# A change to a kernel

A Trainium2 kernel in Tile for eight cores. Each change is traced through the code before it is run; then its result is given, and at the end why.

## The inputs

From the reference program:

~~~python
D_MODEL = 2048
BATCH = 1
SEQ = 256
DEPTH = 1
HEAD_DIM = 128
A_HEADS = 4
A_WIDTH = A_HEADS * HEAD_DIM
A_BLOCK = 256
A_TOPK = 3
A_QCHUNK = 32
RPE_BUCKETS = 32
RPE_MAX_DIST = 128
B_HEADS = 4
B_DK = 128
B_DV = 256
B_KWIDTH = B_HEADS * B_DK
B_VWIDTH = B_HEADS * B_DV
B_LOWRANK = 16
B_GATE_NORM = 16.0
B_CHUNK = 64
C_GROUPS = 4
C_GROUP_DIM = 128
C_WIDTH = C_GROUPS * C_GROUP_DIM
C_CHUNK = 128
N_BRANCH = 3
D_FF = 4 * D_MODEL
EPS = 1e-6
NEG_INF = -1e30
IN_WIDTHS = (A_WIDTH, A_WIDTH, A_WIDTH, B_KWIDTH, B_KWIDTH, B_VWIDTH, B_VWIDTH, B_LOWRANK, C_WIDTH, C_WIDTH, D_MODEL, D_MODEL, D_MODEL)
IN_WIDTH = sum(IN_WIDTHS)
kernel_name = "hybrid_moba_gla_gmlp_block"
_first_inputs = setup_float32
_narrow_inputs = setup_float32
~~~

The reference program's inputs, by name, type and shape, before any split over the cores:

~~~text
x: bfloat16 [1, 256, 2048]
rpe_table: bfloat16 [32, 4]
norm1_g: bfloat16 [1, 2048]
w_in: bfloat16 [1, 2048, 11792]
q_norm_g: bfloat16 [1, 128]
k_norm_g: bfloat16 [1, 128]
gla_lr_w: bfloat16 [1, 16, 512]
gla_lr_b: bfloat16 [1, 512]
gla_out_g: bfloat16 [1, 256]
sg_ln_g: bfloat16 [1, 512]
sg_ln_b: bfloat16 [1, 512]
sg_w: bfloat16 [1, 4, 128, 128]
sg_b: bfloat16 [1, 4, 128]
w_br_a: bfloat16 [1, 512, 2048]
w_br_b: bfloat16 [1, 1024, 2048]
w_br_c: bfloat16 [1, 512, 2048]
w_o: bfloat16 [1, 2048, 2048]
norm2_g: bfloat16 [1, 2048]
w_ff1: bfloat16 [1, 2048, 8192]
w_ff2: bfloat16 [1, 8192, 2048]
~~~

## The kernel

This version passes the check below. Parts that the changes do not touch are left out, as marked.

~~~python
import contextlib
import math
import numpy as np
import concourse.bass as bass
from concourse import mybir
BF = mybir.dt.bfloat16
F32 = mybir.dt.float32
ACT = mybir.ActivationFunctionType
OP = mybir.AluOpType
AX = mybir.AxisListType
EPS = 1e-6
NEG = -1e30
GROUP = [list(range(8))]
C8 = ("core_a", "core_b", "hbm")
def input_shard_spec():
    return {
        "w_br_a": (None, None, C8),
        "w_br_b": (None, None, C8),
        "w_br_c": (None, None, C8),
        "w_o": (None, None, C8),
        "norm2_g": (None, C8),
        "w_ff1": (None, None, C8),
        "w_ff2": (None, None, C8),
    }
def _bias_basis():
    j = np.arange(512)
    dist = 255 - j
    n = np.maximum(dist, 0)
    nf = np.maximum(n, 1).astype(np.float32)
    large = 16 + (np.log(nf / np.float32(16)) / np.float32(math.log(8.0)) * np.float32(16)).astype(np.int32)
    large = np.minimum(large, 31)
    bucket = np.where(n < 16, n, large)
    basis = np.zeros((33, 512), np.float32)
    valid = dist >= 0
    basis[bucket[valid], j[valid]] = 1.0
    basis[32, ~valid] = NEG
    return basis
def kernel(tc, ins, outs):
# ... lines 39 to 41 left out
    spid = nc.sync.partition_id()
    w_in = ins["w_in"][0].rearrange("(k p) c -> p k c", p=128)
    c_ident = nc.inline_tensor(np.eye(128, dtype=np.float32), name="c_ident")
    c_basis = nc.inline_tensor(_bias_basis(), name="c_basis")
    s = np.arange(128)[:, None]
    t = np.arange(128)[None, :]
    gmask = ((s <= t) & (s // 64 == t // 64)).astype(np.float32)
    cmask = (s <= t).astype(np.float32)
    c_gmask = nc.inline_tensor(gmask, name="c_gmask")
    c_cmask = nc.inline_tensor(cmask, name="c_cmask")
    scr = nc.dram_tensor("bias_scr", [2, 128, 512], BF)
    with contextlib.ExitStack() as st:
        K = st.enter_context(tc.sbuf_pool(name="keep", bufs=1))
        PG = st.enter_context(tc.psum_pool(name="pg", bufs=2))
        PT = st.enter_context(tc.psum_pool(name="pt", bufs=2))
        PM = st.enter_context(tc.psum_pool(name="pm", bufs=4))
        def mmt(w=512):
            return PM.tile([128, 512], F32, name="mm")
        def gt_():
            return PG.tile([128, 512], F32, name="gg")
        def trt():
            return PT.tile([128, 8, 128], BF, name="tr")
        wbr = K.tile([128, 16, 256], BF, name="wbr")
        wo = K.tile([128, 16, 256], BF, name="wo")
        w1 = K.tile([128, 16, 1024], BF, name="w1")
        w2 = K.tile([128, 64, 256], BF, name="w2")
        gth = K.tile([128, 6, 256], BF, name="gth")
        ypay = K.tile([128, 512], BF, name="ypay")
        yall = K.tile([128, 8, 512], BF, name="yall")
        mpay = K.tile([128, 512], BF, name="mpay")
        mall = K.tile([128, 8, 512], BF, name="mall")
        hpay = K.tile([128, 512], BF, name="hpay")
        hall = K.tile([128, 8, 512], BF, name="hall")
        xo = K.tile([128, 2, 256], BF, name="xo")
        xoT = K.tile([128, 2, 256], F32, name="xoT")
        g2 = K.tile([128, 2], F32, name="g2")
        g2h = K.tile([128, 2], F32, name="g2h")
        hrow = K.tile([128, 2, 256], F32, name="hrow")
        ssq = K.tile([128, 2], F32, name="ssq")
        ident = K.tile([128, 128], BF, name="ident")
        identf = K.tile([128, 128], F32, name="identf")
        mhalf = K.tile([128, 2], F32, name="mhalf")
        nc.vector.memset(mhalf[:], -0.5)
        def rsq(ap):
            nc.gpsimd.tensor_tensor(out=ap, in0=ap, in1=mhalf[:, 0:ap.shape[1]], op=OP.pow)
        with tc.collective(replica_groups=GROUP, shared_outs=[yall[:], mall[:], hall[:]], sems=3) as cc:
            with tc.sbuf_pool(name="early", bufs=1) as E:
                pre = contextlib.ExitStack()
                X = pre.enter_context(tc.sbuf_pool(name="pre", bufs=1))
                x = X.tile([128, 2, 2048], BF, name="x")
                g1 = X.tile([128, 2048], BF, name="g1")
                xT = E.tile([128, 16, 256], BF, name="xT")
                wbuf = E.tile([128, 16, 1024], BF, name="wbuf")
                wg = E.tile([128, 3, 16, 256], BF, name="wg")
                rstd = E.tile([128, 2], F32, name="rstd")
                rbc = E.tile([128, 256], F32, name="rbc")
                xv = ins["x"][0].rearrange("(t p) d -> p t d", p=128)
                for i in range(2):
                    nc.sync.dma_start(out=x[:, i, :], in_=xv[:, i, :])
                nc.gpsimd.dma_start(out=identf[:], in_=c_ident[:, :])
                nc.scalar.dma_start(out=g1[:], in_=ins["norm1_g"][0:1, :].to_broadcast([128, 2048]))
                nc.vector.tensor_copy(ident[:], identf[:])
                ss = E.tile([128, 2], F32, name="ss")
                rb = E.tile([128, 2, 128], F32, name="rb")
                for i in range(2):
                    nc.scalar.activation(out=w2[:, 56:64, :].rearrange("p a b -> p (a b)"), in_=x[:, i, :], func=ACT.Square, accum_out=ss[:, i:i + 1])
                    xg = X.tile([128, 2048], BF, name=f"xg{i}")
                    nc.vector.tensor_tensor(out=xg[:], in0=x[:, i, :], in1=g1[:], op=OP.mult)
                    for b in range(2):
# ... lines 111 to 114 left out
                        if b == 0:
                            nc.vector.tensor_copy(xT[:, 0:8, i * 128:(i + 1) * 128], ps[:])
                        else:
                            nc.scalar.copy(xT[:, 8:16, i * 128:(i + 1) * 128], ps[:])
# ... lines 119 to 126 left out
                def gates():
                    for gi in range(3):
                        off = 5648 + 2048 * gi
                        nc.sync.dma_start(out=wg[:, gi], in_=w_in[:, :, bass.ds(spid * 256 + off, 256)])
                    for gi in range(3):
                        for j in range(2):
                            ps = gt_()
                            for k in range(16):
                                nc.tensor.matmul(ps[:, 0:256], lhsT=wg[:, gi, k, j * 128:(j + 1) * 128], rhs=xT[:, k, :], start=(k == 0), stop=(k == 15))
                            gl = E.tile([128, 256], F32, name="gl", bufs=2)
                            nc.vector.tensor_tensor(out=gl[:], in0=ps[:, 0:256], in1=rbc[:], op=OP.mult)
                            nc.scalar.activation(out=gth[:, gi * 2 + j, :], in_=gl[:], func=ACT.Tanh, scale=0.5)
                def load_wbr():
                    nc.sync.dma_start(out=wbr[:, 0:4], in_=ins["w_br_a"][0].rearrange("(k p) c -> p k c", p=128))
                    nc.sync.dma_start(out=wbr[:, 4:12], in_=ins["w_br_b"][0].rearrange("(k p) c -> p k c", p=128))
                    nc.sync.dma_start(out=wbr[:, 12:16], in_=ins["w_br_c"][0].rearrange("(k p) c -> p k c", p=128))
                def arm_b(A):
                    h = spid // 2
# ... lines 145 to 147 left out
                    nc.sync.dma_start(out=wlr, in_=w_in[:, :, 4608:4624])
                    nc.sync.dma_start(out=wk, in_=w_in[:, :, bass.ds(h * 128 + 2048, 128)])
                    nc.sync.dma_start(out=wq, in_=w_in[:, :, bass.ds(h * 128 + 1536, 128)])
                    nc.sync.dma_start(out=wv, in_=w_in[:, :, bass.ds(h * 256 + 2560, 256)])
                    nc.sync.dma_start(out=wr, in_=w_in[:, :, bass.ds(h * 256 + 3584, 256)])
                    lrw = A.tile([16, 128], BF, name="lrw")
                    nc.sync.dma_start(out=lrw[:], in_=ins["gla_lr_w"][0][:, bass.ds(h * 128, 128)])
                    lrb16 = A.tile([128, 1], BF, name="lrb16")
                    nc.sync.dma_start(out=lrb16[:], in_=ins["gla_lr_b"][0, bass.ds(h * 128, 128)].rearrange("(p o) -> p o", o=1))
                    ong = A.tile([128, 256], BF, name="ong")
                    nc.scalar.dma_start(out=ong[:], in_=ins["gla_out_g"][0:1, :].to_broadcast([128, 256]))
                    gm = A.tile([128, 128], F32, name="gm")
                    nc.scalar.dma_start(out=gm[:], in_=c_gmask[:, :])
                    gmi = A.tile([128, 128], mybir.dt.uint32, name="gmi")
                    nc.vector.tensor_copy(gmi[:], gm[:])
                    lrb = A.tile([128, 1], F32, name="lrb")
                    nc.vector.tensor_copy(lrb[:], lrb16[:])
                    rmask = A.tile([128, 4, 64], F32, name="rmask")
                    nc.gpsimd.memset(rmask[:], 1.0)
                    nc.gpsimd.memset(rmask[:, :, 0:1], 0.0)
                    qz = A.tile([128, 3, 128], BF, name="qz")
                    nc.gpsimd.memset(qz[:], 0.0)
                    a_sb = A.tile([128, 2, 128], BF, name="a_sb")
# ... lines 171 to 174 left out
                    lrT = A.tile([16, 256], BF, name="lrT")
# ... lines 176 to 181 left out
                    az = A.tile([128, 256], F32, name="az")
                    mz = A.tile([128, 256], F32, name="mz")
# ... lines 184 to 188 left out
                    bc = A.tile([128, 256], F32, name="bc")
                    nc.vector.tensor_tensor_scan(out=bc[:], data0=rmask[:].rearrange("p a b -> p (a b)"), data1=mz[:], initial=0.0, op0=OP.mult, op1=OP.add)
                    ep = A.tile([128, 256], F32, name="ep")
                    en = A.tile([128, 256], F32, name="en")
                    ed = A.tile([128, 256], F32, name="ed")
# ... lines 194 to 198 left out
                    epr = A.tile([128, 256], F32, name="epr")
# ... lines 200 to 202 left out
                    kinv = A.tile([128, 256], BF, name="kinv")
                    kend = A.tile([128, 256], BF, name="kend")
                    qd = A.tile([128, 256], BF, name="qd")
# ... lines 206 to 217 left out
                    kes = A.tile([128, 2, 128], BF, name="kes")
# ... lines 219 to 224 left out
                    v = A.tile([128, 2, 256], BF, name="v")
# ... lines 226 to 230 left out
                    S = []
                    for c in range(3):
# ... lines 233 to 235 left out
                        sc = A.tile([128, 256], BF, name=f"S{c}")
# ... lines 237 to 243 left out
                    rs = A.tile([128, 2, 256], F32, name="rs")
                    rl = A.tile([128, 2, 256], F32, name="rl")
                    hr = A.tile([128, 2], F32, name="hr")
# ... lines 247 to 254 left out
                    oss = A.tile([128, 2], F32, name="oss")
                    yb = A.tile([128, 2, 256], BF, name="yb")
                    for i in range(2):
# ... lines 258 to 264 left out
                        oj = A.tile([128, 256], F32, name="oj")
# ... lines 266 to 273 left out
                def arm_a(A):
                    a = spid // 4
                    wq, wk, wv = wbuf[:, :, 0:256], wbuf[:, :, 256:512], wbuf[:, :, 512:768]
                    nc.sync.dma_start(out=wq, in_=w_in[:, :, bass.ds(a * 256, 256)])
                    nc.sync.dma_start(out=wk, in_=w_in[:, :, bass.ds(a * 256 + 512, 256)])
                    nc.sync.dma_start(out=wv, in_=w_in[:, :, bass.ds(a * 256 + 1024, 256)])
                    tab = A.tile([33, 2], BF, name="tab")
                    nc.vector.memset(tab[:], 1.0)
                    nc.sync.dma_start(out=tab[0:32, :], in_=ins["rpe_table"][:, bass.ds(a * 2, 2)])
                    basis = A.tile([33, 512], BF, name="basis")
                    nc.gpsimd.dma_start(out=basis[:], in_=c_basis[:, :])
                    tabb = A.tile([33, 2, 128], BF, name="tabb")
                    nc.vector.tensor_copy(tabb[:], tab[:].rearrange("p (h o) -> p h o", o=1).to_broadcast([33, 2, 128]))
                    rrs = A.tile([128, 2, 512], BF, name="rrs")
# ... lines 288 to 292 left out
                    bias = A.tile([128, 2, 2, 256], BF, name="bias")
# ... lines 294 to 296 left out
                    qg16 = A.tile([128, 2], BF, name="qg16")
                    nc.scalar.dma_start(out=qg16[:, 0:1], in_=ins["q_norm_g"][0, :].rearrange("(p o) -> p o", o=1))
                    nc.scalar.dma_start(out=qg16[:, 1:2], in_=ins["k_norm_g"][0, :].rearrange("(p o) -> p o", o=1))
                    qkg = A.tile([128, 1], F32, name="qkg")
                    qgf = A.tile([128, 2], F32, name="qgf")
                    nc.vector.tensor_copy(qgf[:], qg16[:])
                    nc.vector.tensor_scalar(out=qkg[:], in0=qgf[:, 0:1], scalar1=qgf[:, 1:2], scalar2=128 ** -0.5, op0=OP.mult, op1=OP.mult)
                    r2 = A.tile([128, 2], F32, name="r2")
                    nc.vector.tensor_tensor(out=r2[:], in0=rstd[:], in1=rstd[:], op=OP.mult)
                    nc.vector.tensor_scalar(out=r2[:], in0=r2[:], scalar1=1.0 / 128, scalar2=None, op0=OP.mult)
                    qkT = A.tile([128, 2, 2, 256], BF, name="qkT")
                    qs = A.tile([128, 2, 4], F32, name="qs")
                    for qi, w in ((0, wq), (1, wk)):
                        pq = mmt()
                        for i in range(2):
                            for k in range(16):
                                nc.tensor.matmul(pq[:, i * 256:(i + 1) * 256], lhsT=xT[:, k, i * 128:(i + 1) * 128], rhs=w[:, k, :], start=(k == 0), stop=(k == 15))
                            for hh in range(2):
                                qj = A.tile([128, 128], F32, name="qj")
# ... lines 316 to 320 left out
                            qn = A.tile([128, 2, 128], BF, name="qn", bufs=2)
# ... lines 322 to 330 left out
                    v = A.tile([128, 2, 256], BF, name="va")
# ... lines 332 to 336 left out
                    pT = A.tile([128, 2, 3, 128], BF, name="pT")
                    for hh in range(2):
                        for i in range(2):
# ... lines 340 to 342 left out
                            sc = A.tile([128, 256], F32, name="sc", bufs=2)
                            mx = A.tile([128, 2], F32, name="mx", bufs=2)
                            nc.vector.tensor_tensor(out=sc[:, 0:n], in0=pc[:, 0:n], in1=bias[:, i, hh, 0:n], op=OP.add)
                            nc.vector.tensor_reduce(out=mx[:, 0:1], in_=sc[:, 0:n], axis=AX.X, op=OP.max, negate=True)
                            p = A.tile([128, 256], BF, name="p", bufs=2)
# ... lines 348 to 360 left out
                def arm_c(A):
                    half = pid // 4
                    wv, wu = wbuf[:, :, 0:512], wbuf[:, :, 512:1024]
                    for b in range(2):
                        nc.sync.dma_start(out=wv[:, 8 * b:8 * b + 8], in_=w_in[:, 8 * b:8 * b + 8, 5136:5648])
                    for b in range(2):
                        nc.sync.dma_start(out=wu[:, 8 * b:8 * b + 8], in_=w_in[:, 8 * b:8 * b + 8, 4624:5136])
                    xc = A.tile([128, 16, 128], BF, name="xc")
                    nc.vector.tensor_copy(xc[:], xT[:, :, bass.ds(half * 128, 128)])
                    rc = A.tile([128, 1], F32, name="rc")
                    nc.vector.tensor_copy(rc[:], rstd[:, bass.ds(half, 1)])
                    rbcc = A.tile([128, 128], F32, name="rbcc")
                    nc.vector.tensor_copy(rbcc[:], rbc[:, bass.ds(half * 128, 128)])
                    lng = A.tile([128, 512], BF, name="lng")
                    lnb = A.tile([128, 512], BF, name="lnb")
                    sgb = A.tile([128, 512], BF, name="sgb")
                    sgw = A.tile([128, 4, 128], BF, name="sgw")
                    nc.scalar.dma_start(out=lng[:], in_=ins["sg_ln_g"][0:1, :].to_broadcast([128, 512]))
                    nc.scalar.dma_start(out=lnb[:], in_=ins["sg_ln_b"][0:1, :].to_broadcast([128, 512]))
                    nc.scalar.dma_start(out=sgb[:], in_=ins["sg_b"].rearrange("o g t -> o (g t)").to_broadcast([128, 512]))
                    nc.scalar.dma_start(out=sgw[:], in_=ins["sg_w"][0].rearrange("g t s -> t g s"))
                    cm = A.tile([128, 128], F32, name="cm")
                    nc.gpsimd.dma_start(out=cm[:], in_=c_cmask[:, :])
                    cmi = A.tile([128, 128], mybir.dt.uint16, name="cmi")
                    nc.vector.tensor_copy(cmi[:], cm[:])
                    wT = A.tile([128, 4, 128], BF, name="wT")
                    nc.vector.memset(wT[:], 0.0)
                    pt = trt()
                    for g in range(4):
                        nc.tensor.transpose(pt[:, g, :], sgw[:, g, :], ident[:])
                    for g in range(4):
                        nc.vector.copy_predicated(out=wT[:, g, :], mask=cmi[:], data=pt[:, g, :])
                    pv = mmt()
                    for k in range(16):
                        nc.tensor.matmul(pv[:], lhsT=xc[:, k, :], rhs=wv[:, k, :], start=(k == 0), stop=(k == 15))
                    gv = A.tile([128, 512], F32, name="gv")
                    mu = A.tile([128, 4], F32, name="mu")
                    nc.scalar.activation(out=gv[:], in_=pv[:], func=ACT.Gelu_apprx_tanh, scale=rc[:], accum_out=mu[:, 0:1])
                    nc.vector.tensor_scalar(out=mu[:, 1:2], in0=mu[:, 0:1], scalar1=-1.0 / 512, scalar2=None, op0=OP.mult)
                    gj = A.tile([128, 512], F32, name="gj")
                    nc.scalar.activation(out=gj[:], in_=gv[:], func=ACT.Square, bias=mu[:, 1:2], accum_out=mu[:, 2:3])
                    nc.vector.tensor_scalar(out=mu[:, 2:3], in0=mu[:, 2:3], scalar1=1.0 / 512, scalar2=EPS, op0=OP.mult, op1=OP.add)
                    rsq(mu[:, 2:3])
                    nc.vector.tensor_scalar(out=gv[:], in0=gv[:], scalar1=mu[:, 1:2], scalar2=mu[:, 2:3], op0=OP.add, op1=OP.mult)
                    nc.vector.tensor_tensor(out=gv[:], in0=gv[:], in1=lng[:], op=OP.mult)
                    vl = A.tile([128, 512], BF, name="vl")
                    nc.vector.tensor_tensor(out=vl[:], in0=gv[:], in1=lnb[:], op=OP.add)
                    pu = mmt()
                    for g in range(4):
                        for k in range(16):
                            nc.tensor.matmul(pu[:, g * 128:(g + 1) * 128], lhsT=wu[:, k, g * 128:(g + 1) * 128], rhs=xc[:, k, :], start=(k == 0), stop=(k == 15))
                    ul = A.tile([128, 4, 128], F32, name="ul")
                    nc.vector.tensor_tensor(out=ul[:], in0=pu[:].rearrange("p (g t) -> p g t", g=4), in1=rbcc[:].rearrange("p (o t) -> p o t", o=1).to_broadcast([128, 4, 128]), op=OP.mult)
                    nc.scalar.activation(out=ul[:], in_=ul[:], func=ACT.Gelu_apprx_tanh)
                    pm = mmt()
                    for g in range(4):
                        nc.tensor.matmul(pm[:, g * 128:(g + 1) * 128], lhsT=vl[:, g * 128:(g + 1) * 128], rhs=wT[:, g, :], start=True, stop=True)
                    mx = A.tile([128, 512], F32, name="mxc")
                    nc.vector.tensor_tensor(out=mx[:], in0=pm[:], in1=sgb[:], op=OP.add)
                    nc.vector.tensor_tensor(out=ypay[:], in0=mx[:], in1=ul[:].rearrange("p g t -> p (g t)"), op=OP.mult)
                with tc.If(pid % 2 == 1) as odd:
                    with tc.If(pid % 4 == 1) as isa:
                        with tc.sbuf_pool(name="arma", bufs=1) as A:
# ... lines 424 to 426 left out
                    with isa.Else():
                        with tc.sbuf_pool(name="armc", bufs=1) as A:
# ... lines 429 to 431 left out
                with odd.Else():
                    with tc.sbuf_pool(name="armb", bufs=1) as A:
# ... lines 434 to 438 left out
            nc.sync.dma_start(out=wo[:], in_=ins["w_o"][0].rearrange("(k p) c -> p k c", p=128))
            nc.sync.dma_start(out=xo[:], in_=ins["x"][0].rearrange("(t p) d -> p t d", p=128)[:, :, bass.ds(spid * 256, 256)])
            g2b = K.tile([128, 2], BF, name="g2b")
            nc.sync.dma_start(out=g2b[:], in_=ins["norm2_g"][0, :].rearrange("(j p) -> p j", p=128))
            nc.vector.tensor_copy(g2[:], g2b[:])
# ... lines 444 to 450 left out
            w1v = ins["w_ff1"][0].rearrange("(k p) c -> p k c", p=128)
            for b in range(8):
                nc.sync.dma_start(out=w1[:, 2 * b:2 * b + 2], in_=w1v[:, 2 * b:2 * b + 2])
            w2v = ins["w_ff2"][0].rearrange("(r p) c -> p r c", p=128)
            for b in range(8):
                nc.sync.dma_start(out=w2[:, 8 * b:8 * b + 8], in_=w2v[:, 8 * b:8 * b + 8])
            def ya(i):
                return yall[:, 1 + 4 * (i // 2), (i % 2) * 256:(i % 2) * 256 + 256]
            def yb_(i):
                return yall[:, 2 * (i // 2), (i % 2) * 256:(i % 2) * 256 + 256]
            def yc(g):
                return yall[:, 3:8:4, g * 128:(g + 1) * 128]
            with tc.sbuf_pool(name="mid", bufs=1) as M:
                for j in range(2):
                    cols = slice(j * 128, (j + 1) * 128)
                    acc = None
                    for gi, src, base, n in ((0, ya, 0, 4), (2, yc, 12, 4), (1, yb_, 4, 8)):
# ... lines 468 to 473 left out
                        m = M.tile([128, 256], F32, name=f"m{gi}", bufs=2)
# ... lines 475 to 477 left out
                        else:
                            dst = mpay[:, j * 256:(j + 1) * 256] if gi == 1 else m[:]
                            nc.vector.tensor_tensor(out=dst, in0=acc[:], in1=m[:], op=OP.add)
                            acc = m
                inc = cc.remote_dma_broadcast_einops(mall[:], mpay[:], remote_sem=cc.sems[1], repeat="R p f -> S p R f")
                cc.wait_inc(cc.sems[1], inc, acquire=[mall[:]])
                for j in range(2):
                    ps = mmt()
                    for k in range(16):
                        nc.tensor.matmul(ps[:, 0:256], lhsT=wo[:, k, j * 128:(j + 1) * 128], rhs=mall[:, k // 2, (k % 2) * 256:(k % 2) * 256 + 256], start=(k == 0), stop=(k == 15))
                    nc.vector.scalar_tensor_tensor(out=hpay[:, j * 256:(j + 1) * 256], in0=ps[:, 0:256], scalar=g2h[:, j:j + 1], in1=xoT[:, j, :], op0=OP.mult, op1=OP.add)
                inc = cc.remote_dma_broadcast_einops(hall[:], hpay[:], remote_sem=cc.sems[2], repeat="R p f -> S p R f")
                cc.wait_inc(cc.sems[2], inc, acquire=[hall[:]])
                for i in range(2):
                    ps = mmt()
                    for k in range(16):
                        c0 = (k % 2) * 256 + i * 128
                        nc.tensor.matmul(ps[:, 0:256], lhsT=mall[:, k // 2, c0:c0 + 128], rhs=wo[:, k, :], start=(k == 0), stop=(k == 15))
                    nc.vector.scalar_tensor_tensor(out=hrow[:, i, :], in0=ps[:, 0:256], scalar=0.5, in1=xo[:, i, :], op0=OP.mult, op1=OP.add)
                    hj = M.tile([128, 256], F32, name="hj")
                    nc.scalar.activation(out=hj[:], in_=hrow[:, i, :], func=ACT.Square, accum_out=ssq[:, i:i + 1])
        with tc.sbuf_pool(name="late", bufs=1) as L:
            NP = 4
            apay = [L.tile([128, 516 if q == 0 else 512], BF, name=f"ap{q}") for q in range(NP)]
            aall = [L.tile([128, 8, 516 if q == 0 else 512], BF, name=f"aa{q}") for q in range(NP)]
            fpay = L.tile([128, 2, 256], BF, name="fpay")
            fall = [L.tile([128, 8, 256], BF, name=f"fall{i}") for i in range(2)]
            tot = L.tile([128, 2], F32, name="tot")
            with tc.collective(replica_groups=GROUP, shared_outs=[a[:] for a in aall] + [f[:] for f in fall], sems=NP + 2) as cc:
                nc.vector.tensor_copy(apay[0][:, 512:514], ssq[:])
                nc.vector.tensor_tensor(out=apay[0][:, 514:516], in0=ssq[:], in1=apay[0][:, 512:514], op=OP.subtract)
                for q in range(NP):
                    for mm in range(2):
                        m = q * 2 + mm
                        ps = mmt()
                        for k in range(16):
                            nc.tensor.matmul(ps[:, 0:256], lhsT=w1[:, k, m * 128:(m + 1) * 128], rhs=hall[:, k // 2, (k % 2) * 256:(k % 2) * 256 + 256], start=(k == 0), stop=(k == 15))
                        rl = L.tile([128, 256], F32, name="rl", bufs=2)
                        nc.scalar.activation(out=rl[:], in_=ps[:, 0:256], func=ACT.Relu)
                        nc.vector.tensor_tensor(out=apay[q][:, mm * 256:(mm + 1) * 256], in0=rl[:], in1=rl[:], op=OP.mult)
                    inc = cc.remote_dma_broadcast_einops(aall[q][:], apay[q][:], remote_sem=cc.sems[q], repeat="R p f -> S p R f")
                    cc.wait_inc(cc.sems[q], inc, acquire=[aall[q][:]])
                tot4 = L.tile([128, 4], F32, name="tot4")
# ... lines 521 to 525 left out
                for q in range(NP):
                    seq = [(r, mm, i) for r in range(8) for mm in range(2) for i in range(2)]
                    if q == NP - 1:
                        seq.sort(key=lambda z: z[2])
                    for r, mm, i in seq:
# ... lines 531 to 540 left out
~~~

## The check

Each version is built for the chip and then run in the instruction-level simulator with its race detector on. The run must end, and the outputs must be finite and agree with the reference within bounds. A version can fail by a data race, a semaphore race, a deadlock, NaN or inf, wrong values, a read of memory that it has not written, or a refusal by the build. The simulator fills memory that was never written with NaN and refuses most reads of bytes that still belong to an earlier tile. Tile gives a tile its slot at its first write; tiles of one tag take their slots in the order in which the code first writes them, while other ready work may be reordered; a deadlock over slots is found when the kernel is built.

## Change 1, to the kernel above

~~~diff
--- before.py
+++ after.py
@@ -41,16 +41,21 @@
     pid = nc.partition_id()
     spid = nc.sync.partition_id()
     w_in = ins["w_in"][0].rearrange("(k p) c -> p k c", p=128)
-    c_ident = nc.inline_tensor(np.eye(128, dtype=np.float32), name="c_ident")
     c_basis = nc.inline_tensor(_bias_basis(), name="c_basis")
-    s = np.arange(128)[:, None]
-    t = np.arange(128)[None, :]
-    gmask = ((s <= t) & (s // 64 == t // 64)).astype(np.float32)
-    cmask = (s <= t).astype(np.float32)
-    c_gmask = nc.inline_tensor(gmask, name="c_gmask")
-    c_cmask = nc.inline_tensor(cmask, name="c_cmask")
     scr = nc.dram_tensor("bias_scr", [2, 128, 512], BF)
+    DEP = mybir.DependencyInfo(mybir.DependencyClass.Sync, mybir.DependencyReason.DATA)
+    chain = []
+    holds = []
+    def load(dst, src):
+        d = nc.sync.dma_start(out=dst, in_=src)
+        for w in holds:
+            tc.add_manual_dep(d.ins, w, DEP, reason="load behind exchange")
+        holds.clear()
+        if len(chain) >= 4:
+            tc.add_manual_dep(d.ins, chain[-4], DEP, reason="bounded loads in flight")
+        chain.append(d.ins.name)
     with contextlib.ExitStack() as st:
+        st.enter_context(tc.manual_schedule(engines={mybir.EngineType.SP}))
         K = st.enter_context(tc.sbuf_pool(name="keep", bufs=1))
         PG = st.enter_context(tc.psum_pool(name="pg", bufs=2))
         PT = st.enter_context(tc.psum_pool(name="pt", bufs=2))
@@ -69,9 +74,9 @@
         ypay = K.tile([128, 512], BF, name="ypay")
         yall = K.tile([128, 8, 512], BF, name="yall")
         mpay = K.tile([128, 512], BF, name="mpay")
-        mall = K.tile([128, 8, 512], BF, name="mall")
+        mall = [K.tile([128, 8, 256], BF, name=f"mall{j}") for j in range(2)]
         hpay = K.tile([128, 512], BF, name="hpay")
-        hall = K.tile([128, 8, 512], BF, name="hall")
+        hall = [K.tile([128, 8, 256], BF, name=f"hall{j}") for j in range(2)]
         xo = K.tile([128, 2, 256], BF, name="xo")
         xoT = K.tile([128, 2, 256], F32, name="xoT")
         g2 = K.tile([128, 2], F32, name="g2")
@@ -84,7 +89,16 @@
         nc.vector.memset(mhalf[:], -0.5)
         def rsq(ap):
             nc.gpsimd.tensor_tensor(out=ap, in0=ap, in1=mhalf[:, 0:ap.shape[1]], op=OP.pow)
-        with tc.collective(replica_groups=GROUP, shared_outs=[yall[:], mall[:], hall[:]], sems=3) as cc:
+        ones = K.tile([128, 128], F32, name="ones")
+        nc.gpsimd.memset(ones[:], 1.0)
+        nc.gpsimd.affine_select(out=identf[:], in_=ones[:], pattern=[[-1, 128]], compare_op=OP.is_equal, fill=0.0, base=0, channel_multiplier=1)
+        nc.vector.tensor_copy(ident[:], identf[:])
+        warm = K.tile([128, 512], BF, name="warm")
+        nc.vector.memset(warm[:], 0.0)
+        wps = PG.tile([128, 512], F32, name="gg")
+        for _ in range(9):
+            nc.tensor.matmul(wps[:], lhsT=warm[:, 0:128], rhs=warm[:], start=True, stop=True)
+        with tc.collective(replica_groups=GROUP, shared_outs=[yall[:]] + [m[:] for m in mall] + [m[:] for m in hall], sems=5) as cc:
             with tc.sbuf_pool(name="early", bufs=1) as E:
                 pre = contextlib.ExitStack()
                 X = pre.enter_context(tc.sbuf_pool(name="pre", bufs=1))
@@ -96,26 +110,27 @@
                 rstd = E.tile([128, 2], F32, name="rstd")
                 rbc = E.tile([128, 256], F32, name="rbc")
                 xv = ins["x"][0].rearrange("(t p) d -> p t d", p=128)
+                nc.scalar.dma_start(out=g1[:], in_=ins["norm1_g"][0:1, :].to_broadcast([128, 2048]))
                 for i in range(2):
-                    nc.sync.dma_start(out=x[:, i, :], in_=xv[:, i, :])
-                nc.gpsimd.dma_start(out=identf[:], in_=c_ident[:, :])
-                nc.scalar.dma_start(out=g1[:], in_=ins["norm1_g"][0:1, :].to_broadcast([128, 2048]))
-                nc.vector.tensor_copy(ident[:], identf[:])
+                    load(x[:, i, :], xv[:, i, :])
                 ss = E.tile([128, 2], F32, name="ss")
                 rb = E.tile([128, 2, 128], F32, name="rb")
                 for i in range(2):
                     nc.scalar.activation(out=w2[:, 56:64, :].rearrange("p a b -> p (a b)"), in_=x[:, i, :], func=ACT.Square, accum_out=ss[:, i:i + 1])
                     xg = X.tile([128, 2048], BF, name=f"xg{i}")
-                    nc.vector.tensor_tensor(out=xg[:], in0=x[:, i, :], in1=g1[:], op=OP.mult)
+                    for b in range(2):
+                        hs = slice(b * 1024, (b + 1) * 1024)
+                        nc.vector.tensor_tensor(out=xg[:, hs], in0=x[:, i, hs], in1=g1[:, hs], op=OP.mult)
                     for b in range(2):
                         ps = trt()
                         for k in range(8):
                             kk = b * 8 + k
                             nc.tensor.transpose(ps[:, k, :], xg[:, kk * 128:(kk + 1) * 128], ident[:])
-                        if b == 0:
-                            nc.vector.tensor_copy(xT[:, 0:8, i * 128:(i + 1) * 128], ps[:])
+                        dst = xT[:, 8 * b:8 * b + 8, i * 128:(i + 1) * 128]
+                        if i == 1 and b == 1:
+                            nc.scalar.copy(dst, ps[:])
                         else:
-                            nc.scalar.copy(xT[:, 8:16, i * 128:(i + 1) * 128], ps[:])
+                            nc.vector.tensor_copy(dst, ps[:])
                     nc.vector.tensor_scalar(out=rstd[:, i:i + 1], in0=ss[:, i:i + 1], scalar1=1.0 / 2048, scalar2=EPS, op0=OP.mult, op1=OP.add)
                     rsq(rstd[:, i:i + 1])
                     nc.vector.tensor_copy(rb[:, i, :], rstd[:, i:i + 1].to_broadcast([128, 128]))
@@ -127,7 +142,8 @@
                 def gates():
                     for gi in range(3):
                         off = 5648 + 2048 * gi
-                        nc.sync.dma_start(out=wg[:, gi], in_=w_in[:, :, bass.ds(spid * 256 + off, 256)])
+                        for b in range(4):
+                            load(wg[:, gi, 4 * b:4 * b + 4], w_in[:, 4 * b:4 * b + 4, bass.ds(spid * 256 + off, 256)])
                     for gi in range(3):
                         for j in range(2):
                             ps = gt_()
@@ -137,29 +153,29 @@
                             nc.vector.tensor_tensor(out=gl[:], in0=ps[:, 0:256], in1=rbc[:], op=OP.mult)
                             nc.scalar.activation(out=gth[:, gi * 2 + j, :], in_=gl[:], func=ACT.Tanh, scale=0.5)
                 def load_wbr():
-                    nc.sync.dma_start(out=wbr[:, 0:4], in_=ins["w_br_a"][0].rearrange("(k p) c -> p k c", p=128))
-                    nc.sync.dma_start(out=wbr[:, 4:12], in_=ins["w_br_b"][0].rearrange("(k p) c -> p k c", p=128))
-                    nc.sync.dma_start(out=wbr[:, 12:16], in_=ins["w_br_c"][0].rearrange("(k p) c -> p k c", p=128))
+                    for n, base, cnt in (("w_br_a", 0, 4), ("w_br_c", 12, 4), ("w_br_b", 4, 8)):
+                        for b in range(cnt // 4):
+                            load(wbr[:, base + 4 * b:base + 4 * b + 4], ins[n][0].rearrange("(k p) c -> p k c", p=128)[:, 4 * b:4 * b + 4])
                 def arm_b(A):
                     h = spid // 2
                     wlr = wbuf[:, :, 0:16]
                     wk, wq = wbuf[:, :, 16:144], wbuf[:, :, 144:272]
                     wv, wr = wbuf[:, :, 272:528], wbuf[:, :, 528:784]
-                    nc.sync.dma_start(out=wlr, in_=w_in[:, :, 4608:4624])
-                    nc.sync.dma_start(out=wk, in_=w_in[:, :, bass.ds(h * 128 + 2048, 128)])
-                    nc.sync.dma_start(out=wq, in_=w_in[:, :, bass.ds(h * 128 + 1536, 128)])
-                    nc.sync.dma_start(out=wv, in_=w_in[:, :, bass.ds(h * 256 + 2560, 256)])
-                    nc.sync.dma_start(out=wr, in_=w_in[:, :, bass.ds(h * 256 + 3584, 256)])
+                    load(wlr, w_in[:, :, 4608:4624])
                     lrw = A.tile([16, 128], BF, name="lrw")
                     nc.sync.dma_start(out=lrw[:], in_=ins["gla_lr_w"][0][:, bass.ds(h * 128, 128)])
                     lrb16 = A.tile([128, 1], BF, name="lrb16")
                     nc.sync.dma_start(out=lrb16[:], in_=ins["gla_lr_b"][0, bass.ds(h * 128, 128)].rearrange("(p o) -> p o", o=1))
+                    for w, off, n in ((wk, 2048, 128), (wq, 1536, 128), (wv, 2560, 256), (wr, 3584, 256)):
+                        for b in range(4):
+                            load(w[:, 4 * b:4 * b + 4, :], w_in[:, 4 * b:4 * b + 4, bass.ds(h * n + off, n)])
                     ong = A.tile([128, 256], BF, name="ong")
-                    nc.scalar.dma_start(out=ong[:], in_=ins["gla_out_g"][0:1, :].to_broadcast([128, 256]))
-                    gm = A.tile([128, 128], F32, name="gm")
-                    nc.scalar.dma_start(out=gm[:], in_=c_gmask[:, :])
+                    nc.gpsimd.dma_start(out=ong[:], in_=ins["gla_out_g"][0:1, :].to_broadcast([128, 256]))
+                    gm = A.tile([128, 2, 64], F32, name="gm")
+                    nc.gpsimd.affine_select(out=gm[:].rearrange("p a b -> p (a b)"), in_=ones[:], pattern=[[1, 128]], compare_op=OP.is_ge, fill=0.0, base=0, channel_multiplier=-1)
+                    nc.gpsimd.affine_select(out=gm[:, 1, :], in_=gm[:, 1, :], pattern=[[0, 64]], compare_op=OP.is_ge, fill=0.0, base=-64, channel_multiplier=1)
                     gmi = A.tile([128, 128], mybir.dt.uint32, name="gmi")
-                    nc.vector.tensor_copy(gmi[:], gm[:])
+                    nc.vector.tensor_copy(gmi[:], gm[:].rearrange("p a b -> p (a b)"))
                     lrb = A.tile([128, 1], F32, name="lrb")
                     nc.vector.tensor_copy(lrb[:], lrb16[:])
                     rmask = A.tile([128, 4, 64], F32, name="rmask")
@@ -274,9 +290,9 @@
                 def arm_a(A):
                     a = spid // 4
                     wq, wk, wv = wbuf[:, :, 0:256], wbuf[:, :, 256:512], wbuf[:, :, 512:768]
-                    nc.sync.dma_start(out=wq, in_=w_in[:, :, bass.ds(a * 256, 256)])
-                    nc.sync.dma_start(out=wk, in_=w_in[:, :, bass.ds(a * 256 + 512, 256)])
-                    nc.sync.dma_start(out=wv, in_=w_in[:, :, bass.ds(a * 256 + 1024, 256)])
+                    for w, off in ((wq, 0), (wk, 512), (wv, 1024)):
+                        for b in range(4):
+                            load(w[:, 4 * b:4 * b + 4, :], w_in[:, 4 * b:4 * b + 4, bass.ds(a * 256 + off, 256)])
                     tab = A.tile([33, 2], BF, name="tab")
                     nc.vector.memset(tab[:], 1.0)
                     nc.sync.dma_start(out=tab[0:32, :], in_=ins["rpe_table"][:, bass.ds(a * 2, 2)])
@@ -295,8 +311,8 @@
                         n = 128 * (i + 1)
                         nc.gpsimd.dma_start(out=bias[:, i, :, 0:n], in_=bass.AP(tensor=scr, offset=255 - 128 * i, ap=[[511, 128], [128 * 512, 2], [1, n]]))
                     qg16 = A.tile([128, 2], BF, name="qg16")
-                    nc.scalar.dma_start(out=qg16[:, 0:1], in_=ins["q_norm_g"][0, :].rearrange("(p o) -> p o", o=1))
-                    nc.scalar.dma_start(out=qg16[:, 1:2], in_=ins["k_norm_g"][0, :].rearrange("(p o) -> p o", o=1))
+                    nc.gpsimd.dma_start(out=qg16[:, 0:1], in_=ins["q_norm_g"][0, :].rearrange("(p o) -> p o", o=1))
+                    nc.gpsimd.dma_start(out=qg16[:, 1:2], in_=ins["k_norm_g"][0, :].rearrange("(p o) -> p o", o=1))
                     qkg = A.tile([128, 1], F32, name="qkg")
                     qgf = A.tile([128, 2], F32, name="qgf")
                     nc.vector.tensor_copy(qgf[:], qg16[:])
@@ -361,10 +377,9 @@
                 def arm_c(A):
                     half = pid // 4
                     wv, wu = wbuf[:, :, 0:512], wbuf[:, :, 512:1024]
-                    for b in range(2):
-                        nc.sync.dma_start(out=wv[:, 8 * b:8 * b + 8], in_=w_in[:, 8 * b:8 * b + 8, 5136:5648])
-                    for b in range(2):
-                        nc.sync.dma_start(out=wu[:, 8 * b:8 * b + 8], in_=w_in[:, 8 * b:8 * b + 8, 4624:5136])
+                    for w, off in ((wv, 5136), (wu, 4624)):
+                        for b in range(8):
+                            load(w[:, 2 * b:2 * b + 2], w_in[:, 2 * b:2 * b + 2, off:off + 512])
                     xc = A.tile([128, 16, 128], BF, name="xc")
                     nc.vector.tensor_copy(xc[:], xT[:, :, bass.ds(half * 128, 128)])
                     rc = A.tile([128, 1], F32, name="rc")
@@ -375,12 +390,12 @@
                     lnb = A.tile([128, 512], BF, name="lnb")
                     sgb = A.tile([128, 512], BF, name="sgb")
                     sgw = A.tile([128, 4, 128], BF, name="sgw")
-                    nc.scalar.dma_start(out=lng[:], in_=ins["sg_ln_g"][0:1, :].to_broadcast([128, 512]))
-                    nc.scalar.dma_start(out=lnb[:], in_=ins["sg_ln_b"][0:1, :].to_broadcast([128, 512]))
-                    nc.scalar.dma_start(out=sgb[:], in_=ins["sg_b"].rearrange("o g t -> o (g t)").to_broadcast([128, 512]))
-                    nc.scalar.dma_start(out=sgw[:], in_=ins["sg_w"][0].rearrange("g t s -> t g s"))
+                    nc.gpsimd.dma_start(out=lng[:], in_=ins["sg_ln_g"][0:1, :].to_broadcast([128, 512]))
+                    nc.gpsimd.dma_start(out=lnb[:], in_=ins["sg_ln_b"][0:1, :].to_broadcast([128, 512]))
+                    nc.gpsimd.dma_start(out=sgb[:], in_=ins["sg_b"].rearrange("o g t -> o (g t)").to_broadcast([128, 512]))
+                    nc.gpsimd.dma_start(out=sgw[:], in_=ins["sg_w"][0].rearrange("g t s -> t g s"))
                     cm = A.tile([128, 128], F32, name="cm")
-                    nc.gpsimd.dma_start(out=cm[:], in_=c_cmask[:, :])
+                    nc.gpsimd.affine_select(out=cm[:], in_=ones[:], pattern=[[1, 128]], compare_op=OP.is_ge, fill=0.0, base=0, channel_multiplier=-1)
                     cmi = A.tile([128, 128], mybir.dt.uint16, name="cmi")
                     nc.vector.tensor_copy(cmi[:], cm[:])
                     wT = A.tile([128, 4, 128], BF, name="wT")
@@ -420,26 +435,37 @@
                     nc.vector.tensor_tensor(out=ypay[:], in0=mx[:], in1=ul[:].rearrange("p g t -> p (g t)"), op=OP.mult)
                 with tc.If(pid % 2 == 1) as odd:
                     with tc.If(pid % 4 == 1) as isa:
-                        with tc.sbuf_pool(name="arma", bufs=1) as A:
+                        with tc.sbuf_pool(name="arma", bufs=1, reuse_waits="tile") as A:
                             arm_a(A)
                             gates()
                             load_wbr()
                     with isa.Else():
-                        with tc.sbuf_pool(name="armc", bufs=1) as A:
+                        with tc.sbuf_pool(name="armc", bufs=1, reuse_waits="tile") as A:
                             arm_c(A)
                             gates()
                             load_wbr()
                 with odd.Else():
-                    with tc.sbuf_pool(name="armb", bufs=1) as A:
+                    with tc.sbuf_pool(name="armb", bufs=1, reuse_waits="tile") as A:
                         arm_b(A)
                         gates()
                         load_wbr()
             inc = cc.remote_dma_broadcast_einops(yall[:], ypay[:], remote_sem=cc.sems[0], repeat="R p f -> S p R f")
             cc.wait_inc(cc.sems[0], inc, acquire=[yall[:]])
-            nc.sync.dma_start(out=wo[:], in_=ins["w_o"][0].rearrange("(k p) c -> p k c", p=128))
+            chain.clear()
+            g2b = K.tile([128, 2], BF, name="g2b")
             nc.sync.dma_start(out=xo[:], in_=ins["x"][0].rearrange("(t p) d -> p t d", p=128)[:, :, bass.ds(spid * 256, 256)])
-            g2b = K.tile([128, 2], BF, name="g2b")
             nc.sync.dma_start(out=g2b[:], in_=ins["norm2_g"][0, :].rearrange("(j p) -> p j", p=128))
+            w1v = ins["w_ff1"][0].rearrange("(k p) c -> p k c", p=128)
+            w2v = ins["w_ff2"][0].rearrange("(r q m p) c -> p r q m c", p=128, q=4, m=2)
+            w2s = w2[:].rearrange("p (r q m) c -> p r q m c", q=4, m=2)
+            def load_w1(q):
+                for b in range(4):
+                    load(w1[:, 4 * b:4 * b + 4, q * 256:(q + 1) * 256], w1v[:, 4 * b:4 * b + 4, q * 256:(q + 1) * 256])
+            def load_w2(q):
+                for b in range(4):
+                    load(w2s[:, 2 * b:2 * b + 2, q], w2v[:, 2 * b:2 * b + 2, q])
+            for b in range(4):
+                load(wo[:, 4 * b:4 * b + 4], ins["w_o"][0].rearrange("(k p) c -> p k c", p=128)[:, 4 * b:4 * b + 4])
             nc.vector.tensor_copy(g2[:], g2b[:])
             nc.vector.tensor_scalar(out=g2h[:], in0=g2[:], scalar1=0.5, scalar2=None, op0=OP.mult)
             pt = trt()
@@ -448,18 +474,13 @@
                     nc.tensor.transpose(pt[:, j * 2 + i, :], xo[:, i, j * 128:(j + 1) * 128], ident[:])
             for j in range(2):
                 nc.vector.tensor_scalar(out=xoT[:, j, :], in0=pt[:, j * 2:j * 2 + 2, :].rearrange("p a b -> p (a b)"), scalar1=g2[:, j:j + 1], scalar2=None, op0=OP.mult)
-            w1v = ins["w_ff1"][0].rearrange("(k p) c -> p k c", p=128)
-            for b in range(8):
-                nc.sync.dma_start(out=w1[:, 2 * b:2 * b + 2], in_=w1v[:, 2 * b:2 * b + 2])
-            w2v = ins["w_ff2"][0].rearrange("(r p) c -> p r c", p=128)
-            for b in range(8):
-                nc.sync.dma_start(out=w2[:, 8 * b:8 * b + 8], in_=w2v[:, 8 * b:8 * b + 8])
             def ya(i):
                 return yall[:, 1 + 4 * (i // 2), (i % 2) * 256:(i % 2) * 256 + 256]
             def yb_(i):
                 return yall[:, 2 * (i // 2), (i % 2) * 256:(i % 2) * 256 + 256]
             def yc(g):
                 return yall[:, 3:8:4, g * 128:(g + 1) * 128]
+            mlast = []
             with tc.sbuf_pool(name="mid", bufs=1) as M:
                 for j in range(2):
                     cols = slice(j * 128, (j + 1) * 128)
@@ -477,22 +498,31 @@
                             acc = m
                         else:
                             dst = mpay[:, j * 256:(j + 1) * 256] if gi == 1 else m[:]
-                            nc.vector.tensor_tensor(out=dst, in0=acc[:], in1=m[:], op=OP.add)
+                            last = nc.vector.tensor_tensor(out=dst, in0=acc[:], in1=m[:], op=OP.add)
                             acc = m
-                inc = cc.remote_dma_broadcast_einops(mall[:], mpay[:], remote_sem=cc.sems[1], repeat="R p f -> S p R f")
-                cc.wait_inc(cc.sems[1], inc, acquire=[mall[:]])
+                    mlast.append(last)
+                load_w1(0)
                 for j in range(2):
-                    ps = mmt()
-                    for k in range(16):
-                        nc.tensor.matmul(ps[:, 0:256], lhsT=wo[:, k, j * 128:(j + 1) * 128], rhs=mall[:, k // 2, (k % 2) * 256:(k % 2) * 256 + 256], start=(k == 0), stop=(k == 15))
-                    nc.vector.scalar_tensor_tensor(out=hpay[:, j * 256:(j + 1) * 256], in0=ps[:, 0:256], scalar=g2h[:, j:j + 1], in1=xoT[:, j, :], op0=OP.mult, op1=OP.add)
-                inc = cc.remote_dma_broadcast_einops(hall[:], hpay[:], remote_sem=cc.sems[2], repeat="R p f -> S p R f")
-                cc.wait_inc(cc.sems[2], inc, acquire=[hall[:]])
+                    inc = cc.remote_dma_broadcast_einops(mall[j][:], mpay[:, j * 256:(j + 1) * 256], remote_sem=cc.sems[1 + j], repeat="R p f -> S p R f")
+                    cc.wait_inc(cc.sems[1 + j], inc, acquire=[mall[j][:]])
+                holds.append(mlast[1].ins.name)
+                load_w1(1)
+                pso = [mmt() for _ in range(2)]
+                for jj in range(2):
+                    for j in range(2):
+                        for r in range(8):
+                            nc.tensor.matmul(pso[j][:, 0:256], lhsT=wo[:, 2 * r + jj, j * 128:(j + 1) * 128], rhs=mall[jj][:, r, :], start=(jj == 0 and r == 0), stop=(jj == 1 and r == 7))
+                for j in range(2):
+                    hl = nc.vector.scalar_tensor_tensor(out=hpay[:, j * 256:(j + 1) * 256], in0=pso[j][:, 0:256], scalar=g2h[:, j:j + 1], in1=xoT[:, j, :], op0=OP.mult, op1=OP.add)
+                    inc = cc.remote_dma_broadcast_einops(hall[j][:], hpay[:, j * 256:(j + 1) * 256], remote_sem=cc.sems[3 + j], repeat="R p f -> S p R f")
+                    cc.wait_inc(cc.sems[3 + j], inc, acquire=[hall[j][:]])
+                holds.append(hl.ins.name)
+                load_w1(2)
+                load_w1(3)
                 for i in range(2):
                     ps = mmt()
                     for k in range(16):
-                        c0 = (k % 2) * 256 + i * 128
-                        nc.tensor.matmul(ps[:, 0:256], lhsT=mall[:, k // 2, c0:c0 + 128], rhs=wo[:, k, :], start=(k == 0), stop=(k == 15))
+                        nc.tensor.matmul(ps[:, 0:256], lhsT=mall[k % 2][:, k // 2, i * 128:(i + 1) * 128], rhs=wo[:, k, :], start=(k == 0), stop=(k == 15))
                     nc.vector.scalar_tensor_tensor(out=hrow[:, i, :], in0=ps[:, 0:256], scalar=0.5, in1=xo[:, i, :], op0=OP.mult, op1=OP.add)
                     hj = M.tile([128, 256], F32, name="hj")
                     nc.scalar.activation(out=hj[:], in_=hrow[:, i, :], func=ACT.Square, accum_out=ssq[:, i:i + 1])
@@ -506,28 +536,33 @@
             with tc.collective(replica_groups=GROUP, shared_outs=[a[:] for a in aall] + [f[:] for f in fall], sems=NP + 2) as cc:
                 nc.vector.tensor_copy(apay[0][:, 512:514], ssq[:])
                 nc.vector.tensor_tensor(out=apay[0][:, 514:516], in0=ssq[:], in1=apay[0][:, 512:514], op=OP.subtract)
+                pcur = None
                 for q in range(NP):
+                    pss = [mmt() for _ in range(2)]
+                    seq = [(mm, jj, r) for mm in range(2) for jj in range(2) for r in range(8)]
+                    if q == 0:
+                        seq.sort(key=lambda z: (z[1], z[0]))
+                    for mm, jj, r in seq:
+                        m = q * 2 + mm
+                        nc.tensor.matmul(pss[mm][:, 0:256], lhsT=w1[:, 2 * r + jj, m * 128:(m + 1) * 128], rhs=hall[jj][:, r, :], start=(jj == 0 and r == 0), stop=(jj == 1 and r == 7))
                     for mm in range(2):
-                        m = q * 2 + mm
-                        ps = mmt()
-                        for k in range(16):
-                            nc.tensor.matmul(ps[:, 0:256], lhsT=w1[:, k, m * 128:(m + 1) * 128], rhs=hall[:, k // 2, (k % 2) * 256:(k % 2) * 256 + 256], start=(k == 0), stop=(k == 15))
                         rl = L.tile([128, 256], F32, name="rl", bufs=2)
-                        nc.scalar.activation(out=rl[:], in_=ps[:, 0:256], func=ACT.Relu)
-                        nc.vector.tensor_tensor(out=apay[q][:, mm * 256:(mm + 1) * 256], in0=rl[:], in1=rl[:], op=OP.mult)
+                        nc.scalar.activation(out=rl[:], in_=pss[mm][:, 0:256], func=ACT.Relu)
+                        al = nc.vector.tensor_tensor(out=apay[q][:, mm * 256:(mm + 1) * 256], in0=rl[:], in1=rl[:], op=OP.mult)
                     inc = cc.remote_dma_broadcast_einops(aall[q][:], apay[q][:], remote_sem=cc.sems[q], repeat="R p f -> S p R f")
                     cc.wait_inc(cc.sems[q], inc, acquire=[aall[q][:]])
+                    load_w2(q)
                 tot4 = L.tile([128, 4], F32, name="tot4")
                 nc.vector.tensor_reduce(out=tot4[:], in_=aall[0][:, :, 512:516].rearrange("p r t -> p t r"), axis=AX.X, op=OP.add)
                 nc.vector.tensor_tensor(out=tot[:], in0=tot4[:, 0:2], in1=tot4[:, 2:4], op=OP.add)
                 nc.vector.tensor_scalar(out=tot[:], in0=tot[:], scalar1=1.0 / 2048, scalar2=EPS, op0=OP.mult, op1=OP.add)
                 nc.vector.reciprocal(out=tot[:], in_=tot[:])
                 pf = [gt_() for _ in range(2)]
-                for q in range(NP):
-                    seq = [(r, mm, i) for r in range(8) for mm in range(2) for i in range(2)]
-                    if q == NP - 1:
-                        seq.sort(key=lambda z: z[2])
-                    for r, mm, i in seq:
+                for qs in ((0,), (1,), (2, 3)):
+                    seq = [(q, r, mm, i) for q in qs for r in range(8) for mm in range(2) for i in range(2)]
+                    if len(qs) == 2:
+                        seq.sort(key=lambda z: z[3])
+                    for q, r, mm, i in seq:
                         first = q == 0 and r == 0 and mm == 0
                         last = q == NP - 1 and r == 7 and mm == 1
                         nc.tensor.matmul(pf[i][:, 0:256], lhsT=aall[q][:, r, mm * 256 + i * 128:mm * 256 + i * 128 + 128], rhs=w2[:, r * 8 + q * 2 + mm, :], start=first, stop=last)
~~~

### Trace

1. The hunks, in order.
- Constants: `c_ident`, `c_gmask`, `c_cmask` go. `load` is added with manual dependencies through `chain` and `holds`, and SP gets `manual_schedule`.
- `mall` and `hall` become two [128, 8, 256] tiles each. `ones` and `warm` are added, `identf` comes from `affine_select`, and nine warm matmuls use tag "gg". `sems` goes from 3 to 5.
- x goes through `load`, the multiply by g1 is halved, and the engines of the xT copies change.
- Gate, wbr and arm weight loads are split. Small loads move to gpsimd. `gm` and `cm` come from `affine_select`.
- Arm pools get `reuse_waits="tile"`.
- wo, w1 and w2 are loaded in slices, with some loads held.
- Each middle exchange is split in two, and `pso` holds two open groups.
- The up projection uses `pss`, and the down projection regroups q as (0,), (1,), (2, 3).

2. Masks. `identf` keeps 1.0 where s - t == 0. `cm` keeps t - s >= 0, which is `s <= t`. `gm` first keeps s <= t; then its half t >= 64 keeps s - 64 >= 0. For t < 64, s <= t already implies s < 64. At (s, t) = (10, 70) the second select gives 0; at (70, 80), 1; at (64, 63), 0. These equal the old masks. Operands are SBUF only, so GpSimd's lack of PSUM access is not touched. `ones` is memset before its first read.

3. Do the moved small loads stay legal? `ong`, `lng`, `lnb`, `sgb`, `sgw` and `qg16` are BF tiles with sources on the same plain copy path; gpsimd issues them by SWDGE. Every destination is still written before the consumer that names it.

4. Space, in bytes per partition, with small tiles at 32. Keep:
- 8192 + 8192 + 32768 + 32768 (wbr, wo, w1, w2) = 81920.
- gth 3072, ypay, mpay and hpay 3072, yall, mall and hall 24576: 112640.
- xo 1024, xoT 2048, hrow 2048, ident 256, identf 512: 118528.
- ones 512, warm 1024, five small tiles 160: 120224.

Early: xT 8192, wbuf 32768, wg 24576, rbc 1024, rb 1024, gl 2048, small 64: 69696. Together 189920.

The pre pool adds x 8192, g1 4096, xg0 and xg1 8192, in all 210400. arm_b's printed tiles are:
- lrw 256, lrb16 32, ong 512, gm 512, gmi 512, lrb 32, rmask 1024, qz 768, a_sb 512, lrT 512: 4672.
- az, mz, bc, ep, en, ed, epr 7168; kinv, kend, qd 1536; kes 512; v 1024; S0 to S2 1536: 16448.
- rs 2048, rl 2048, hr and oss 64, yb 1024, oj 1024: 22656.

The sum is 212576. The Trainium skill's SBUF page gives about 208 KiB usable. The printed tiles fit with about 250 bytes to spare; arm_b is partly left out, so an unseen tile would matter. arm_c adds 19776, and arm_a is smaller.

5. Do the warm matmuls harm a later "gg" tile? PG has 2 slots, PT 2 and PM 4, eight banks of 2 KiB. `wps` is one full bank, never read, and released after the ninth matmul. Each later group begins with `start` true. `warm` is memset first.

6. xT. For i = 0 both halves go to vector; for i = 1, b = 1 goes to scalar. Destinations are `8 * b:8 * b + 8`, covering k 0 to 15, and the xg halves cover columns 0 to 2047.

7. Do split weight loads cover the old columns? arm_b: wk is at h * 128 + 2048, wq at h * 128 + 1536, wv at h * 256 + 2560, wr at h * 256 + 3584, as before. arm_a: a * 256 plus 0, 512, 1024. arm_c: eight pieces of 2 cover 16. wbr: bases 0, 12, then 4 and 8. All match.

8. Can `chain` form a cycle? Load n waits on load n - 4, an earlier SP instruction. The x loads are entries 0 and 1, so the third arm_a load is first to wait, on x piece 0. SP keeps program order, and each edge points backward.

9. `chain` is not cleared between `isa` and its Else. arm_a adds 12 loads, `gates()` 12, `load_wbr()` 4. The first arm_c load therefore takes `chain[-4]`, the w_br_a load of a branch this core never runs. Does it wait for ever? The tracked tiles wbuf, wg, gth and wbr are written in all three branches too. How a manual Sync edge over sibling branches is lowered is not settled by the printed lines, and the Trainium skill does not say. It stays a risk, not a finding. `chain.clear()` follows the branches.

10. Holds. The first `load_w1(1)` waits on `mlast[1]`, the vector add writing mpay's second half. That add needs wbr, gth and yall, all earlier in SP order. The first `load_w1(2)` waits on `hl`, which needs wo, xo, g2b and both mall exchanges, again all earlier. `holds.clear()` leaves one holder each. No backward need exists even if SP issues the exchanges.

11. Exchanges. Sem 0 serves yall, 1 and 2 mall[0] and mall[1], 3 and 4 hall. `sems=5` matches, and each is incremented by one exchange and waited on once with its own acquire. Every core sends j = 0 before j = 1, so a wait on sem 1 needs no later send. mpay's slice is read after its add; all five destinations are in `shared_outs`.

12. Indices. Old column block k used `mall[:, k // 2, (k % 2) * 256 ...]`; the new one is `mall[k % 2][:, k // 2]`. `wo[:, 2 * r + jj]` with `mall[jj][:, r]` is the same k: r = 0, jj = 0 gives 0; r = 3, jj = 1 gives 7; r = 7, jj = 1 gives 15. hall agrees.

13. Two open groups: does one `start` wipe the other? The PSUM page limits the clear to one bank and its quadrants. `pso[0]` and `pso[1]` are full-bank tiles in different slots. Each starts at jj = 0, r = 0 and stops at jj = 1, r = 7. For `pss`, q = 0 is sorted by jj then mm, keeping r in order; tag "mm" has four slots, so a pair plus its predecessor fits.

14. w2: row r * 1024 + q * 256 + m * 128 + p maps to w2 index r * 8 + q * 2 + m, the index read at the end. r = 7, q = 3, m = 1 gives 63. Four w1 loads per q cover columns q * 256 to q * 256 + 255, read as m = 2q and 2q + 1. The Square scratch in w2[56:64] is overwritten under Tile's tracking.

15. Down projection: `first` occurs once per i, at q = 0, r = 0, mm = 0. Groups (0,), (1,), then (2, 3) sorted by i: pf[0] gets all of q 2 and 3, ending at r = 7, mm = 1, then pf[1]. Each has 64 matmuls in its own bank.

16. Weighing: arithmetic, indices, banks and semaphores close. Two doubts remain, both possible rather than certain: the margin of about 250 bytes in arm_b and the sibling-branch edge. The riskiest new access is the w1 and w2 slice loading under manual order, closed by Tile's tracking and the backward edges of `chain[-4]`. The forecast is a pass.

Verdict before the run: it passes the check (chance of passing: 70 in 100).

### Result

The version deadlocked.

~~~text
concourse.bass_interp.DeadlockException: Deadlock detected!
Core 0, ins I-236, BassTileConditionalBlock from kernel.py::436 deadlocked waiting for instruction I-949, InstDMACopy from kernel.py::50 to complete in instruction I-236
Core 0, ins I-236, BassTileConditionalBlock from kernel.py::436 deadlocked waiting for instruction I-951, InstDMACopy from kernel.py::50 to complete in instruction I-236
Core 0, ins I-1343, BassTilePoolBoundary (release boundary of pool early) from kernel.py::102 deadlocked waiting for instruction I-1048, InstTensorTensor from kernel.py::216 to complete in instruction I-1343
Core 0, ins I-1343, BassTilePoolBoundary (release boundary of pool early) from kernel.py::102 deadlocked waiting for instruction I-746, InstMatmult from kernel.py::426 to complete in instruction I-1343
Core 0, ins I-1343, BassTilePoolBoundary (release boundary of pool early) from kernel.py::102 deadlocked waiting for instruction I-444, InstMatmult from kernel.py::351 to complete in instruction I-1343
Core 0, ins I-1343, BassTilePoolBoundary (release boundary of pool early) from kernel.py::102 deadlocked waiting for instruction I-1325, InstMatmult from kernel.py::151 to complete in instruction I-1343
Core 0, ins I-1343, BassTilePoolBoundary (release boundary of pool early) from kernel.py::102 deadlocked waiting for instruction I-1023, InstMatmult from /
~~~

## Trying a fix

Step 9 found it. Line 436 is `with tc.If(pid % 2 == 1) as odd`, block I-236; line 50 is the DMA in `load`. I-949 and I-951 are likely loads on a sibling-arm edge, which never completes on core 0. I-1343 merely waits behind. Each arm needs an empty `chain`.

~~~diff
--- before.py
+++ after.py
@@ -437,4 +437,5 @@
                     with tc.If(pid % 4 == 1) as isa:
                         with tc.sbuf_pool(name="arma", bufs=1, reuse_waits="tile") as A:
+                            chain.clear()
                             arm_a(A)
                             gates()
@@ -442,4 +443,5 @@
                     with isa.Else():
                         with tc.sbuf_pool(name="armc", bufs=1, reuse_waits="tile") as A:
+                            chain.clear()
                             arm_c(A)
                             gates()
@@ -447,4 +449,5 @@
                 with odd.Else():
                     with tc.sbuf_pool(name="armb", bufs=1, reuse_waits="tile") as A:
+                        chain.clear()
                         arm_b(A)
                         gates()
~~~

Every `chain[-4]` inside an arm now names a load of that same arm, and the existing clear covers the join, so no manual edge crosses an arm boundary. The two x loads fall out of the bound, which only allows more loads in flight; no tile or byte is added. A fault hidden behind the deadlock remains possible: arm_b's narrow space margin, or the order of the later held loads. Chance of passing: 82 in 100.

The patched version was refused by the build.

~~~text
ValueError: Unable to balance aps with more than 3 dims for APs w2_120 and w_ff2 with shapes [128, 2, 2, 256] and [128, 2, 2, 256]; aps [[16384, 128], [2048, 2], [256, 2], [1, 256]] and [[256, 128], [262144, 2], [32768, 2], [1, 256]]
Generated at kernel.py:50
ant_traceback:   File "test.py", line 546, in test_kernel
_ret = kernel(tc, ins, outs)
File "kernel.py", line 557, in kernel
load_w2(q)
File "kernel.py", line 469, in load_w2
load(w2s[:, 2 * b:2 * b + 2, q], w2v[:, 2 * b:2 * b + 2, q])
File "kernel.py", line 50, in load
d = nc.sync.dma_start(out=dst, in_=src)
I-1581:  SP DMACopy wait:S[DMAHW0_88]>=128 out=[sym_ap(w2_120)] in=[sym_ap(w_ff2)] queue=qSPDynamicHW mode=Copy oob_is_err=True cce_op=AluOpType.bypass single_packet=False ant_dge_precooked=False  update:S[DMAHW4_88]+=16 layer=timed_kernel
~~~

### A second try, on top of the first

The run shows the first fault gone: the lowering is reached, no deadlock is reported, and another fault it hid now shows. I-1581 is a `load_w2` copy, issued at line 50 from line 469. Its slice `w2s[:, 2 * b:2 * b + 2, q]` keeps p, r, m and c. In w_ff2 their steps are 256, 262144, 32768 and 1: m steps 128 rows of 256 and r steps 1024, so nothing merges. In w2, m and c would merge, but the two sides must be balanced together and the limit is three dims. Change 1 brought this in by slicing by q; the old load ran over consecutive rows. A repair has to fix m inside each copy. Four rows r for one m keep four copies of the same size, at the same places in w2. The printed w1, w_in, wo and wbr slices have three dims.

~~~diff
--- before.py
+++ after.py
@@ -466,6 +466,7 @@
                     load(w1[:, 4 * b:4 * b + 4, q * 256:(q + 1) * 256], w1v[:, 4 * b:4 * b + 4, q * 256:(q + 1) * 256])
             def load_w2(q):
-                for b in range(4):
-                    load(w2s[:, 2 * b:2 * b + 2, q], w2v[:, 2 * b:2 * b + 2, q])
+                for b in range(2):
+                    for m in range(2):
+                        load(w2s[:, 4 * b:4 * b + 4, q, m], w2v[:, 4 * b:4 * b + 4, q, m])
             for b in range(4):
                 load(wo[:, 4 * b:4 * b + 4], ins["w_o"][0].rearrange("(k p) c -> p k c", p=128)[:, 4 * b:4 * b + 4])
~~~

Each copy now has the shape [128, 4, 256], three dims on both sides, with steps 2048 and 1 in w2 and 262144 and 1 in w_ff2 after the partition. Two values of b, four rows and two of m cover all 16 blocks of q once. Four loads per q remain, so the `chain[-4]` bound is unchanged, and no space is added. What remains is a further refusal by the build, or a fault that only the simulated run can show, such as a race in the split exchanges or the PSUM groups. Chance of passing: 83 in 100.

The patched version passed the check.

The pass confirms both cures; nothing ran on a chip. "which never completes on core 0" is false: the build stopped while ordering instructions, and block I-236 waited on a copy inside itself. Whose loads I-949 and I-951 are was guessed at unprinted numbering. "A repair has to fix m inside each copy" is too strong: copies that each take one row block r and keep m and c would have three dims as well. Given up are arm_a's two waits on the x loads; its clear was not tested alone. The heads of the `arm_*` functions would also serve.

## Why change 1 failed

The rule comes from the description of conditional blocks: everything inside an If is scheduled as one discrete unit. A manual edge between the two sides of `odd` therefore becomes a wait of that unit on a part of itself, whichever side a core would take. arm_a, arm_c and arm_b are traced in turn and `chain` was emptied only after the join, so arm_b's first four loads named arm_c's last four. The kernel before the change had no `chain`.

The second fault has its own rule, given by the build's message: the two access patterns of a DMA are balanced together and may keep at most three dims. The old w2 load took consecutive row blocks, whose c and row steps fit in three.

On a chip. The build stops while the instructions are being ordered, so no program exists and nothing reaches a chip.

The trace in hindsight. Step 9 reached the right place and left it as a mere risk. It excused the edge because tracked tiles such as wbuf and wbr are also written in every arm. A manual Sync edge names one instruction, and nothing printed showed the writes in sibling arms carrying such an edge. The step also stopped at arm_c and left out the same edge into arm_b, across the outer Else.

Step 8's "each edge points backward" holds for trace order only: once the whole If is one unit, a backward edge between its sides starts and ends on that unit. Step 16 closed the load ordering with that same claim.

Step 14 checked which cells the new w2 slices cover, and rightly, but did not count the dims of one copy. Partition, r, m and c on the w_ff2 side, with steps that do not merge, make four dims, one more than the limit that the build's message gives. Step 16 named the w1 and w2 loads as the riskiest, but for their order, which `chain.clear()` after the join already separates from the arms; for w2 the shape was at fault. The four load forms in `load_w1`, `gates()`, `load_wbr()` and the arms keep three dims.

To carry over. When manual dependencies are taken from a Python list that lives across `tc.If` and its Else, check at the head of each arm which instruction the list names: an edge to an instruction of the sibling arm makes the conditional block wait on itself. When a load is sliced anew, count the dims that do not merge on both sides of the copy, as well as the cells it covers.
